# A change to a kernel

A Trainium2 kernel in Tile for eight cores. Each change is traced through the code before it is run; then its result is given, and at the end why.

## The inputs

From the reference program:

~~~python
D_MODEL = 1024
BATCH = 1
SEQ = 512
DEPTH = 2
A_HEADS = 4
A_KDIM = 128
A_VDIM = 128
A_CHUNK = 64
B_GROUPS = 4
B_GDIM = 128
B_CHUNK = 128
C_QHEADS = 8
C_KVHEADS = 2
C_HDIM = 64
C_WINDOW = 128
C_BLOCK = 128
ROPE_THETA = 500000.0
ROPE_DIM = C_HDIM // 4
N_BRANCH = 3
D_FF = 4 * D_MODEL
EPS = 1e-6
A_KW = A_HEADS * A_KDIM
A_VW = A_HEADS * A_VDIM
B_W = B_GROUPS * B_GDIM
C_QW = C_QHEADS * C_HDIM
C_KVW = C_KVHEADS * C_HDIM
BRANCH_W = A_VW
SPLIT_SIZES = (A_KW, A_VW, A_KW, A_KW, A_VW, B_W, B_W, C_QW, C_KVW, C_KVW, N_BRANCH * D_MODEL)
D_IN = sum(SPLIT_SIZES)
kernel_name = 'hybrid_hgrn2_gmlp_swa_encoder'
_drawn_inputs = setup_float32
def setup_float32(seed: int = 0) -> dict:
    key = jax.random.key(0)
    ks = jax.random.split(key, 14)
    f32 = jnp.float32
    def nrm(k, shape, scale):
        return jax.random.normal(k, shape, f32) * scale
    return {
        'x': nrm(ks[0], (BATCH, SEQ, D_MODEL), 1.0),
        'w_in': nrm(ks[1], (DEPTH, D_MODEL, D_IN), D_MODEL ** -0.5),
        'ln1': 1.0 + nrm(ks[2], (DEPTH, D_MODEL), 0.02),
        'lb_logits': nrm(ks[3], (DEPTH, 2, A_KW), 0.5),
        'a_norm': 1.0 + nrm(ks[4], (DEPTH, A_VDIM), 0.02),
        'w_s': nrm(ks[5], (DEPTH, B_GROUPS, B_CHUNK, B_CHUNK), B_CHUNK ** -0.5),
        'b_s': 1.0 + nrm(ks[6], (DEPTH, B_GROUPS, B_CHUNK), 0.1),
        'sink': nrm(ks[7], (DEPTH, C_QHEADS), 0.5),
        'w_br': nrm(ks[8], (DEPTH, N_BRANCH, BRANCH_W, D_MODEL), BRANCH_W ** -0.5),
        'w_out': nrm(ks[9], (DEPTH, D_MODEL, D_MODEL), D_MODEL ** -0.5),
        'ln2': 1.0 + nrm(ks[10], (DEPTH, D_MODEL), 0.02),
        'w_up': nrm(ks[11], (DEPTH, D_MODEL, D_FF), D_MODEL ** -0.5),
        'w_down': nrm(ks[12], (DEPTH, D_FF, D_MODEL), D_FF ** -0.5),
        'final_norm': 1.0 + nrm(ks[13], (D_MODEL,), 0.02),
    }
def setup_float32(seed=0):
    import zlib
    import numpy as np
    out = dict(_drawn_inputs(seed))
    spreads = {}
    factors = {}
    for name, (base, spread) in spreads.items():
        noise = np.random.default_rng([zlib.crc32(name.encode()), seed]).standard_normal(out[name].shape)
        drawn = base * np.exp(spread * noise) if base else spread * noise
        out[name] = jnp.asarray(drawn.astype(out[name].dtype))
    for name, factor in factors.items():
        out[name] = (out[name] * factor).astype(out[name].dtype)
    return out
def setup_inputs():
    return {k: jnp.asarray(v).astype(jnp.bfloat16) for k, v in setup_float32(0).items()}
~~~

## The kernel

This version passes the check below.

~~~python
import ml_dtypes
import numpy as np
from concourse import bass, mybir
A = mybir.AluOpType
F = mybir.ActivationFunctionType
X = mybir.AxisListType.X
BF = mybir.dt.bfloat16
F32 = mybir.dt.float32
U16 = mybir.dt.uint16
I32 = mybir.dt.int32
GROUPS = [list(range(8))]
EPS = 1e-6
ALL = ("core_a", "core_b", "hbm")
LNEXP = "natural_log_exp_and_others"
def input_shard_spec():
    return {
        "lb_logits": (None, None, ALL),
        "w_s": (None, ("core_a", "core_b"), None, None),
        "b_s": (None, ("core_a", "core_b"), None),
        "sink": (None, ALL),
        "w_up": (None, None, ALL),
        "w_down": (None, ALL, None),
    }
def _constants():
    i = np.arange(128)
    ident = np.eye(128)
    perm = np.zeros((128, 128))
    for base in (0, 64):
        for t in range(8):
            perm[base + t, base + 8 + t] = 1.0
            perm[base + 8 + t, base + t] = 1.0
    ones = np.ones((128, 128))
    r, c = i[:, None], i[None, :]
    neg = -1e30
    mask_prev = np.where(c < r, neg, 0.0)
    mask_next = np.where(c > r, neg, 0.0)
    same64, same32 = (r // 64) == (c // 64), (r // 32) == (c // 32)
    first_r, first_c = r % 32 < 16, (c // 32) % 2 == 0
    mid_f = 1.0 * (same32 & (r <= c)) - 1.0 * (same32 & first_r)
    mid_b = 1.0 * (same32 & (r >= c)) - 1.0 * (same32 & ~first_r)
    to_end_f, to_end_b = same64 & (r > c), same64 & (r < c)
    cum_f, cum_b = same64 & (r <= c), same64 & (r >= c)
    half_f = same32 & np.where(first_c, r > c, r <= c)
    half_b = same32 & np.where(first_c, r >= c, r < c)
    total = (r // 64) == np.array([0, 1, 1, 0])[None, :]
    packed = np.concatenate([ident, ones, perm, mask_prev, mask_next, mid_f, mid_b, to_end_f, to_end_b, cum_f, cum_b, half_f, half_b, total], axis=1)
    s, t = (i % 64)[:, None], (np.arange(256) % 64)[None, :]
    near = (s // 32) == (t // 32)
    diag = np.concatenate([near & (s <= t), near & (s >= t)], axis=1).astype(np.uint16)
    pos = np.arange(512, dtype=np.float64)
    inv = 500000.0 ** (-np.arange(8) * (2.0 / 16))
    ang = (pos[None, :].astype(np.float32) * inv[:, None].astype(np.float32)).astype(np.float64)
    cos = np.ones((128, 512))
    sin = np.zeros((128, 512))
    for base in (0, 64):
        cos[base : base + 8] = np.cos(ang)
        cos[base + 8 : base + 16] = np.cos(ang)
        sin[base : base + 8] = -np.sin(ang)
        sin[base + 8 : base + 16] = np.sin(ang)
    rope = np.concatenate([cos, sin], axis=1).astype(np.float32)
    return packed.astype(ml_dtypes.bfloat16), diag, rope
def kernel(tc, ins, outs):
    nc = tc.nc
    V, S, T, G = nc.vector, nc.scalar, nc.tensor, nc.gpsimd
    packed, diag, rope = _constants()
    c_packed = nc.inline_tensor(packed, name="c_packed")
    c_diag = nc.inline_tensor(diag, name="c_diag")
    c_rope = nc.inline_tensor(rope, name="c_rope")
    pid = nc.partition_id()
    par = (pid % 2) * 64
    with (
        tc.sbuf_pool(name="const", bufs=1) as cp,
        tc.sbuf_pool(name="weights", bufs=1) as wp,
        tc.sbuf_pool(name="work", bufs=1) as sp,
        tc.psum_pool(name="psum", bufs=1) as pp,
    ):
        def psum(name, main=False):
            return pp.tile([128, 512], F32, name=name, tag="main" if main else "side", bufs=5 if main else 3)
        def psum_bf(name, main=False):
            return pp.tile([128, 1024], BF, name=name, tag="main" if main else "side", bufs=5 if main else 3)
        def mm(out, lhsT, rhs, first, last, **kw):
            return T.matmul(out, lhsT=lhsT, rhs=rhs, start=first, stop=last, skip_group_check=True, **kw)
        def busy(n, src=None):
            p = psum("busy")
            for _ in range(n):
                mm(p[:], ident, xnow[0][:, 0, :] if src is None else src, True, True)
        xnow = [None]
        def bc(ap, n):
            return ap.unsqueeze(2).broadcast_to([ap.shape[0], ap.shape[1], n])
        SYNC = mybir.DependencyInfo(mybir.DependencyClass.Sync, mybir.DependencyReason.DATA)
        def after(inst, *earlier):
            for one in earlier:
                if one is not None:
                    tc.add_manual_dep(inst.ins, one.ins.name, SYNC, reason="pace")
            return inst
        def ld(out, in_, *earlier):
            return after(nc.sync.dma_start(out=out, in_=in_), *earlier)
        class Chain:
            def __init__(self, depth):
                self.depth, self.done, self.todo = depth, [], []
            def add(self, out, in_):
                self.todo.append((out, in_))
            def pump(self, n=None, anchor=None):
                n = len(self.todo) if n is None else n
                for _ in range(min(n, len(self.todo))):
                    prev = self.done[-self.depth] if len(self.done) >= self.depth else None
                    self.done.append(ld(*self.todo.pop(0), prev, anchor))
        x = ins["x"][0]
        NC = 13 * 128 + 4
        cst = cp.tile([128, NC], BF, name="cst")
        xo = sp.tile([64, 1024], BF, name="xo", tag="pr")
        ld(xo[:], x[bass.ds(pid * 64, 64), :])
        ld(cst[:, 0:256], c_packed[:, 0:256])
        ident, ones, perm = cst[:, 0:128], cst[:, 128:256], cst[:, 256:384]
        m_prev, m_next = cst[:, 384:512], cst[:, 512:640]
        MX, MY, MU, MW = [[cst[:, 640 + 256 * n + 128 * d : 768 + 256 * n + 128 * d] for d in range(2)] for n in range(4)]
        MT = [cst[:, 1664 + 2 * d : 1666 + 2 * d] for d in range(2)]
        rows0 = cp.tile([16, 128], BF, name="rows0")
        ld(rows0[:], ins["ln1"][:, :].rearrange("l (k p) -> (l k) p", p=128))
        NR = 30
        rows = cp.tile([NR, 128], BF, name="rows")
        ld(rows[0:16, :], ins["ln2"][:, :].rearrange("l (k p) -> (l k) p", p=128))
        ld(rows[16:24, :], ins["final_norm"][:].rearrange("(k p) -> k p", p=128))
        ld(rows[24:26, :], ins["lb_logits"][:, :, :].rearrange("j d k -> j (d k)"))
        ld(rows[26:28, :], ins["b_s"][:, :, :].rearrange("l g q -> (l g) q"))
        ld(rows[28:30, :], ins["a_norm"][:, :])
        sinks = cp.tile([128, 2], BF, name="sinks")
        w_in = [ins["w_in"][l].rearrange("(k p) n -> p k n", p=128) for l in range(2)]
        W = []
        for l in range(2):
            W.append(
                dict(
                    f=wp.tile([128, 8, 128], BF, name=f"wf{l}", tag="wf"),
                    q=wp.tile([128, 8, 128], BF, name=f"wq{l}", tag="wq"),
                    tm=wp.tile([128, 8, 320], BF, name=f"wtm{l}", tag="wtm"),
                    c=wp.tile([128, 8, 128], BF, name=f"wc{l}", tag="wc"),
                    gz=wp.tile([128, 8, 384], BF, name=f"wgz{l}", tag="wgz"),
                    g=wp.tile([128, 8, 512], BF, name=f"wg{l}", tag="wg"),
                    br=wp.tile([128, 12, 1024], BF, name=f"wbr{l}", tag="wbr"),
                    o=wp.tile([128, 8, 1024], BF, name=f"wo{l}", tag="wo"),
                    up=wp.tile([128, 8, 512], BF, name=f"wup{l}", tag="wup"),
                    dn=wp.tile([128, 4, 1024], BF, name=f"wdn{l}", tag="wdn"),
                    ws=wp.tile([128, 128], BF, name=f"wws{l}"),
                )
            )
        def in_parts(l):
            w, src = W[l], w_in[l]
            h, kv, p64 = (pid // 2) * 128, (pid // 4) * 64, pid * 64
            def part(dst, off, n):
                return dst, src[:, :, bass.ds(off, n)]
            return dict(
                f=[part(w["f"][:, :, 0:64], 1024 + p64, 64), part(w["f"][:, :, 64:128], 1536 + p64, 64)],
                c=[part(w["c"][:, :, 0:64], 3584 + p64, 64), part(w["c"][:, :, 64:128], 4096 + kv, 64)],
                tm=[
                    part(w["tm"][:, :, 0:128], 512 + h, 128),
                    part(w["tm"][:, :, 128:192], 3072 + p64, 64),
                    part(w["tm"][:, :, 192:256], 4224 + kv, 64),
                    part(w["tm"][:, :, 256:320], 2560 + p64, 64),
                ],
                q=[part(w["q"][:, :, 64 * d : 64 * d + 64], p64, 64) for d in range(2)],
                gz=[(w["gz"][:, :, 128 * b : 128 * b + 128], src[:, :, bass.ds(4352 + 1024 * b + pid * 128, 128)]) for b in (0, 2, 1)],
                g=[(w["g"][:, k : k + 2, :], src[:, k : k + 2, 2048:2560]) for k in range(0, 8, 2)],
            )
        def br_parts(l):
            src = ins["w_br"][l].rearrange("b (k p) n -> p (b k) n", p=128)
            return [(W[l]["br"][:, k, :], src[:, k, :]) for b in (2, 1, 0) for k in range(4 * b, 4 * b + 4)]
        def o_parts(l):
            src = ins["w_out"][l].rearrange("(k p) n -> p k n", p=128)
            return [(W[l]["o"][:, k, :], src[:, k, :]) for k in range(8)]
        def up_parts(l):
            src = ins["w_up"][l].rearrange("(k p) n -> p k n", p=128)
            return [(W[l]["up"][:, k : k + 2, :], src[:, k : k + 2, :]) for k in range(0, 8, 2)]
        def dn_parts(l):
            src = ins["w_down"][l].rearrange("(k p) n -> p k n", p=128)
            return [(W[l]["dn"][:, k, :], src[:, k, :]) for k in range(4)]
        S.preload_act_table_set(LNEXP)
        parts = in_parts(0)
        for one in parts["f"] + parts["tm"][0:2]:
            nc.scalar.dma_start(out=one[0], in_=one[1])
        for l in range(2):
            ld(sinks[:, l : l + 1], ins["sink"][l, :].unsqueeze(0).broadcast_to([128, 1]))
        rp = cp.tile([128, 1024], F32, name="rp")
        G.memset(rp[:, 0:512], 1.0)
        G.memset(rp[:, 512:1024], 0.0)
        for lo in (0, 64):
            ld(rp[lo : lo + 16, :], c_rope[lo : lo + 16, :])
        def zeros(name, shape):
            o = cp.tile(shape, BF, name=name)
            G.memset(o[:], 0.0)
            return o
        zz = zeros("zz", [128, 128])
        ycp = zeros("ycp", [128, 4, 128])
        ybp = zeros("ybp", [128, 4, 128])
        st = zeros("st", [128, 8, 128])
        qo, ko = zeros("qo", [128, 512]), zeros("ko", [128, 512])
        qz = [zeros("qzf", [128, 512]), zeros("qzb", [128, 512])]
        atd = [zeros("atf", [128, 256]), zeros("atb", [128, 256])]
        onef = cp.tile([128, 128], F32, name="onef")
        G.memset(onef[:], 1.0)
        E_ = mybir.EngineType
        fixed = tc.manual_schedule(engines={E_.PE, E_.Activation, E_.DVE, E_.Pool})
        fixed.__enter__()
        eps = cp.tile([128, 2], F32, name="eps")
        V.memset(eps[:, 0:1], EPS)
        V.memset(eps[:, 1:2], 40.0)
        forty = eps[:, 1:2]
        def rstd_exp(out, ss, scale, p=128):
            S.activation(out=out, in_=ss, func=F.Ln, scale=scale, bias=eps[0:p, 0:1])
            return S.activation(out=out, in_=out, func=F.Exp, scale=-0.5)
        xT = sp.tile([128, 8, 64], F32, name="xT0", tag="xT", bufs=2)
        tx = psum_bf("xot", True)
        for k in range(8):
            T.transpose(tx[:, 64 * k : 64 * k + 64], xo[:, 128 * k : 128 * k + 128], ident[0:64, 0:64])
        xin = tx[:, 0:512].rearrange("p (k f) -> p k f", k=8)
        vec = cp.tile([128, 46], F32, name="vec")
        t = psum_bf("rowt")
        T.transpose(t[:, 0:16], rows0[:], ident[0:16, 0:16])
        V.tensor_copy(vec[:, 0:16], t[:, 0:16])
        lnw = vec[:, 0:40].rearrange("p (w k) -> p w k", k=8)
        class Spread:
            def __init__(self, name, which, pieces):
                self.which, self.n, self.sent, self.added = which, 8 // pieces, 0, 0
                self.xn = sp.tile([128, 8, 512], BF, name="xn_" + name, tag="xn")
                self.rsx = sp.tile([128, 8, 65], F32, name="rsb_" + name, tag="rsb")
                self.rsb = self.rsx[:, :, 0:64]
                self.xw = sp.tile([128, 8, 64], BF, name="xw_" + name, tag="xw")
                self.sq = sp.tile([128, 8, 64], BF, name="sq_" + name, tag="sq")
                self.rs = sp.tile([128, 65], F32, name="rs_" + name, tag="rs")
                self.outs = [self.xn[:], self.rsx[:]]
            def cols(self, c):
                return slice(self.n * c, self.n * c + self.n)
            def piece(self, cc, sem, x_):
                sl = self.cols(self.sent)
                V.tensor_tensor(out=self.xw[:, sl], in0=x_[:, sl], in1=bc(lnw[:, self.which, sl], 64), op=A.mult)
                dst = self.xn[:, sl]
                n = cc.remote_dma_broadcast_einops(dst.rearrange("p k (r f) -> p k r f", r=8), self.xw[:, sl], remote_sem=sem, repeat="R p k f -> S p k R f")
                cc.wait_inc(sem, n, acquire=[dst])
                S.activation(out=self.sq[:, sl], in_=x_[:, sl], func=F.Square)
                self.sent += 1
            def add(self):
                if self.added == 0:
                    self.ss = psum("ss_spread")
                sl = self.cols(self.added)
                for k in range(sl.start, sl.stop):
                    mm(self.ss[:, 0:64], ones, self.sq[:, k, :], k == 0, k == 7)
                    for d in range(2):
                        mm(self.ss[64 * d : 64 * d + 64, 64:65], self.sq[:, k, :], ones[:, 0:1], False, k == 7)
                self.added += 1
            def scale(self, cc, sem):
                self.made = rstd_exp(self.rs[:], self.ss[:, 0:65], 1.0 / 1024)
                n = cc.remote_dma_broadcast_einops(self.rsx[:], self.rs[:], remote_sem=sem, repeat="R p f -> S p R f")
                cc.wait_inc(sem, n, acquire=[self.rsx[:]])
        sent = Spread("l0", 0, 2)
        with tc.collective(replica_groups=GROUPS, shared_outs=sent.outs, sems=3) as cc:
            for c in range(2):
                sent.piece(cc, cc.sems[c], xin)
                sent.add()
            sent.scale(cc, cc.sems[2])
        V.tensor_copy(xT[:], xin)
        t = psum_bf("rowt2")
        T.transpose(t[:, 0:NR], rows[:], ident[0:NR, 0:NR])
        V.tensor_copy(vec[:, 16:46], t[:, 0:NR])
        early = Chain(3)
        for one in parts["tm"][2:] + parts["q"]:
            early.add(*one)
        early.pump(anchor=sent.made)
        ld(cst[:, 256:NC], c_packed[:, 256:NC])
        for one in parts["c"]:
            early.add(*one)
        early.pump()
        m_diag = cp.tile([128, 512], U16, name="m_diag")
        ld(m_diag[:], c_diag[:, :])
        for one in parts["gz"]:
            early.add(*one)
        early.pump()
        for l in range(2):
            ld(W[l]["ws"][:], ins["w_s"][l, 0])
        early.depth = 3
        for one in parts["g"] + br_parts(0) + o_parts(0) + up_parts(0) + dn_parts(0):
            early.add(*one)
        early.pump()
        loads = early
        sm = cp.tile([128, 16], F32, name="sm")
        V.tensor_copy(sm[:, 0:2], sinks[:])
        V.tensor_scalar(out=sm[:, 2:4], in0=sm[:, 0:2], scalar1=-1.0, scalar2=None, op0=A.mult)
        lb, noml = sm[:, 4:5], sm[:, 6:7]
        V.tensor_tensor(out=lb, in0=vec[:, 40:41], in1=vec[:, 41:42], op=A.subtract)
        V.tensor_scalar(out=lb, in0=lb, scalar1=80.0, scalar2=None, op0=A.min)
        S.activation(out=lb, in_=lb, func=F.Exp)
        V.tensor_scalar(out=lb, in0=lb, scalar1=1.0, scalar2=None, op0=A.add)
        V.reciprocal(out=lb, in_=lb)
        V.tensor_scalar(out=noml, in0=lb, scalar1=1.0, scalar2=None, op0=A.subtract)
        def first_z(l, sent, c):
            w, xn = W[l], sent.xn
            if c == 0:
                sent.pz, sent.pq = psum("pz", True), psum("pq", True)
                mm(sent.pz[:], zz[0:1, :], ycp[0:1].rearrange("p i c -> p (i c)"), True, False)
            for i in range(4):
                for k in (2 * c, 2 * c + 1):
                    mm(sent.pz[:, 128 * i : 128 * i + 128], xn[:, k, 128 * i : 128 * i + 128], w["f"][:, k, :], False, k == 7)
        def first_q(l, sent, c):
            for k in (2 * c, 2 * c + 1):
                mm(sent.pq[:], W[l]["q"][:, k, :], sent.xn[:, k, :], k == 0, k == 7)
        def layer(l, sent, xT, lbB=None):
            nonlocal parts
            w = W[l]
            bs, sink, nsink, anorm = vec[:, 42 + l : 43 + l], sm[:, l : l + 1], sm[:, 2 + l : 3 + l], vec[:, 44 + l : 45 + l]
            xn, rsb, rs = sent.xn, sent.rsb, sent.rs[:, 0:64]
            xnow[0] = xn
            def f32t(name, tag=None):
                return sp.tile([128, 512], F32, name=name, tag=tag or name)
            def bft(name):
                return sp.tile([128, 512], BF, name=name)
            def quarters(ap):
                return ap.rearrange("p (i c) -> p i c", i=4)
            v8 = lambda ap: ap.rearrange("p (s f) -> p s f", s=8)
            def cols(wt, p, k0=0, k1=8):
                for k in range(k0, k1):
                    mm(p[:], wt[:, k, :], xn[:, k, :], k == 0, k == 7)
            yA = sp.tile([128, 8, 64], BF, name="yA")
            yB = sp.tile([128, 8, 64], BF, name="yB")
            yC = sp.tile([128, 8, 64], BF, name="yC")
            tg = sp.tile([128, 3, 8, 64], BF, name="tg")
            stat = sp.tile([128, 8], F32, name="stat")
            stats = sp.tile([128, 8, 8], F32, name="stats")
            rC = sp.tile([128, 8, 64], BF, name="rC")
            rG = sp.tile([128, 3, 8, 64], BF, name="rG")
            rB = sp.tile([128, 8, 64], BF, name="rB")
            rA = sp.tile([128, 8, 64], BF, name="rA")
            for c in range(2 * l, 4):
                first_z(l, sent, c)
            for c in range(2, 4 * l):
                first_q(l, sent, c)
            pz, pq = sent.pz, sent.pq
            rsT = sp.tile([128, 4], F32, name="rsT")
            for j in range(2):
                V.tensor_copy(rsT[64 * j : 64 * j + 64, :], sent.rsx[64 * j : 64 * j + 64, j::2, 64])
            qb = bft("qb")
            def q_out():
                S.activation(out=qb[:], in_=pq[:], func=F.Copy, scale=noml if l else -1.0)
            block = tc.collective(replica_groups=GROUPS, shared_outs=[stats[:], rC[:], rG[:], rB[:], rA[:]], sems=7)
            cc = block.__enter__()
            def a2a(dst, src, k):
                n = cc.remote_dma_broadcast_einops(dst, src, remote_sem=cc.sems[k], rearrange="R p S f -> S p R f")
                cc.wait_inc(cc.sems[k], n, acquire=[dst])
            tms = sp.tile([128, 4, 320], BF, name="tms")
            ptm = {}
            def token_major(i, lo=0, hi=320):
                p = ptm[i] = psum("ptm", bool(l) and i == 3)
                for k in range(8):
                    mm(p[:, lo:hi], xn[:, k, 128 * i : 128 * i + 128], w["tm"][:, k, lo:hi], k == 0, k == 7)
            def token_out(i, lo=0, hi=320):
                if (l and i >= 2) or (lo and i < 2):
                    V.tensor_scalar(out=tms[:, i, lo:hi], in0=ptm[i][:, lo:hi], scalar1=rsT[:, i : i + 1], scalar2=None, op0=A.mult)
                    return
                S.activation(out=tms[:, i, lo:hi], in_=ptm[i][:, lo:hi], func=F.Copy, scale=rsT[:, i : i + 1])
            cut_ = 192 if l == 0 else 320
            vA = tms[:, :, 0:128]
            token_major(0, 0, cut_)
            token_major(1, 0, cut_)
            token_major(2, 0, cut_)
            zc = bft("zc")
            cosr, sinr = f32t("cosr"), f32t("sinr")
            G.tensor_tensor(out=v8(cosr[:]), in0=rp[:, 0:512].rearrange("p (s f) -> p s f", s=8), in1=rsb, op=A.mult)
            G.tensor_tensor(out=v8(sinr[:]), in0=rp[:, 512:1024].rearrange("p (s f) -> p s f", s=8), in1=rsb, op=A.mult)
            e, L1 = f32t("e"), f32t("L1")
            L1b = sp.tile([128, 4, 128], BF, name="L1b")
            for i in range(4):
                sl = slice(128 * i, 128 * i + 128)
                V.tensor_scalar(out=e[:, sl], in0=pz[:, sl], scalar1=rsT[:, i : i + 1], scalar2=-40.0, op0=A.mult, op1=A.max)
            for h in range(2):
                sl = slice(256 * h, 256 * h + 256)
                S.activation(out=e[:, sl], in_=e[:, sl], func=F.Exp, scale=-1.0)
                l1b = L1b[:, 2 * h : 2 * h + 2, :]
                l1 = L1[:, sl].rearrange("p (i c) -> p i c", i=2)
                if l == 0:
                    S.activation(out=L1[:, sl], in_=e[:, sl], func=F.Ln, bias=1.0)
                    V.tensor_copy(l1b, l1)
                else:
                    le = sp.tile([128, 2, 128], F32, name="le", bufs=2)
                    V.tensor_tensor(out=le[:], in0=e[:, sl].rearrange("p (i c) -> p i c", i=2), in1=lbB[:].unsqueeze(1).broadcast_to([128, 2, 128]), op=A.mult)
                    S.activation(out=L1[:, sl], in_=e[:, sl], func=F.Ln, bias=1.0)
                    S.activation(out=le[:], in_=le[:], func=F.Ln, bias=1.0)
                    V.tensor_tensor(out=l1b, in0=l1, in1=le[:], op=A.subtract)
            rr = f32t("rr")
            S.activation(out=rr[:], in_=L1[:], func=F.Exp, scale=-1.0)
            token_out(0, 0, cut_)
            if l:
                q_out()
            kkT = bft("kkT")
            V.tensor_scalar(out=kkT[:], in0=rr[:], scalar1=1.0, scalar2=None, op0=A.subtract)
            def sums(M, name):
                p = psum(name, True)
                for i in range(4):
                    for d in range(2):
                        mm(p[64 * d : 64 * d + 64, 128 * i : 128 * i + 128], L1b[:, i, 64 * d : 64 * d + 64], M[d], True, True)
                return p
            pX = sums(MX, "pX")
            pY = psum("pY", True)
            for d in range(2):
                mm(quarters(pY[:])[:, :, 64 * d : 64 * d + 64], MY[d], L1b[:, :, 64 * d : 64 * d + 64], True, True)
            pD = psum("pD")
            for i in range(4):
                for d in range(2):
                    n = 6 - 2 * i if d else 2 * i
                    mm(pD[64 * d : 64 * d + 64, n : n + 2], L1b[:, i, 64 * d : 64 * d + 64], MT[d], True, True)
            xx = f32t("xx")
            V.tensor_scalar(out=xx[:], in0=pX[:], scalar1=80.0, scalar2=-80.0, op0=A.min, op1=A.max)
            if not l:
                token_out(1, 0, cut_)
            E2T = bft("E2T")
            S.activation(out=E2T[:], in_=pY[:], func=F.Exp, scale=-1.0)
            if l:
                token_out(1)
            if l:
                token_major(3)
            pk = psum_bf("pk", True)
            for i in range(4):
                T.transpose(pk[:, 128 * i : 128 * i + 128], kkT[:, 128 * i : 128 * i + 128], ident)
            if not l:
                token_major(3, 0, cut_)
                token_out(2, 0, cut_)
            ksT = bft("ksT")
            V.tensor_tensor(out=ksT[:], in0=kkT[:], in1=E2T[:], op=A.mult)
            if l:
                token_out(2)
                token_out(3)
            Ek, Ed, Wx, E1 = bft("Ek"), bft("Ed"), bft("Wx"), bft("E1")
            pW = sums(MW, "pW")
            S.activation(out=Ek[:], in_=xx[:], func=F.Exp)
            if not l:
                token_out(3, 0, cut_)
            dec = sp.tile([128, 8], F32, name="dec")
            S.activation(out=dec[:], in_=pD[:, 0:8], func=F.Exp, scale=-1.0)
            pS = [psum("pS0", True), psum("pS1", True)]
            def step(n):
                return pS[n % 2][:, 128 * (n // 2) : 128 * (n // 2) + 128]
            for n in range(7):
                for d in range(2):
                    i, j = divmod(7 - n if d else n, 2)
                    tk = slice(64 * j, 64 * j + 64)
                    mm(step(n)[64 * d : 64 * d + 64, :], ksT[tk, 128 * i + 64 * d : 128 * i + 64 * d + 64], vA[tk, i, :], True, True)
            S.activation(out=Wx[:], in_=pW[:], func=F.Exp, scale=-1.0)
            S.copy(st[:, 1, :], step(0))
            if l == 0:
                cols(w["q"], pq)
                q_out()
            S.activation(out=Ed[:], in_=xx[:], func=F.Exp, scale=-1.0)
            pU = sums(MU, "pU")
            S.activation(out=E1[:], in_=pU[:], func=F.Exp, scale=-1.0)
            pc = psum("pc")
            cols(w["c"], pc)
            t1, t2 = bft("t1"), bft("t2")
            av, au = tms[:, :, 128:192], tms[:, :, 256:320]
            gt = sp.tile([128, 4, 64], F32, name="gt")
            G.tensor_tensor(out=gt[:], in0=av, in1=av, op=A.mult)
            C1 = 0.044715 * 1.5957691216057308
            us = sp.tile([128, 2, 256], F32, name="us", tag="rr")
            gut = us[:, 0].rearrange("p (i c) -> p i c", i=4)
            gub = sp.tile([128, 2, 4, 64], F32, name="gub")
            gv, gu = gub[:, 0], gub[:, 1]
            kd, qd = bft("kd"), bft("qd")
            def chain(n):
                V.scalar_tensor_tensor(out=st[:, n + 1, :], in0=st[:, n, :], scalar=dec[:, n : n + 1], in1=step(n), op0=A.mult, op1=A.add)
            def half(ap, d, h):
                return ap[64 * d : 64 * d + 64, 0:512].rearrange("p (b h t) -> p b h t", h=2, t=32)[:, :, h, :]
            V.tensor_tensor(out=kd[:], in0=pk[:, 0:512], in1=Ek[:], op=A.mult)
            for d in range(2):
                V.tensor_tensor(out=half(ko, d, d), in0=half(pk, d, d), in1=half(Wx, d, d), op=A.mult)
            steps = iter(range(1, 7))
            def chain_on(now):
                if now:
                    chain(next(steps))
            for n in range(1 if l else 6):
                chain_on(True)
            for d in range(2):
                V.tensor_tensor(out=half(qo, d, 1 - d), in0=half(qb, d, 1 - d), in1=half(Wx, d, 1 - d), op=A.mult)
                chain_on(l)
            V.tensor_tensor(out=qd[:], in0=qb[:], in1=Ed[:], op=A.mult)
            chain_on(l)
            V.scalar_tensor_tensor(out=gt[:], in0=gt[:], scalar=1.0 / 0.044715, in1=av, op0=A.add, op1=A.mult)
            S.activation(out=gt[:], in_=gt[:], func=F.Exp, scale=-C1)
            chain_on(l)
            V.tensor_tensor(out=qz[0][0:64, :], in0=qb[0:64, :], in1=E1[0:64, :], op=A.mult)
            G.tensor_tensor(out=qz[1][64:128, :], in0=qb[64:128, :], in1=E1[64:128, :], op=A.mult)
            chain_on(l)
            assert next(steps, None) is None
            pO = psum("pO", True)
            for b in range(8):
                i, j = b // 2, b % 2
                mm(pO[64 * j : 64 * j + 64, 64 * i : 64 * i + 64], ko[:, 64 * b : 64 * b + 64], qo[:, 64 * b : 64 * b + 64], True, True)
            pd = [psum("pdf", True), psum("pdb", True)]
            for b in range(8):
                i, j = b // 2, b % 2
                for d in range(2):
                    ft = slice(64 * d, 64 * d + 64)
                    mm(pd[d][64 * j : 64 * j + 64, 64 * i : 64 * i + 64], kd[ft, 64 * b : 64 * b + 64], qd[ft, 64 * b : 64 * b + 64], True, True)
            poA = [psum("poA0", True), psum("poA1", True)]
            for p in poA:
                mm(p[:, 0:256], zz[0:1, :], ycp[0:1].rearrange("p i c -> p (i c)")[:, 0:256], True, False)
            S.copy(out=zc[:], in_=pc[:])
            ato = sp.tile([128, 256], BF, name="ato")
            S.copy(out=ato[:], in_=pO[:, 0:256])
            pgz, gx = {}, {}
            def gate_mm(b, k0, k1):
                if k0 == 0:
                    pgz[b] = psum("pgz")
                cols(w["gz"][:, :, 128 * b : 128 * b + 128], pgz[b], k0, k1)
            psw = psum("psw")
            mm(psw[:], perm, zc[:], True, True)
            G.tensor_tensor(out=t1[:], in0=zc[:], in1=cosr[:], op=A.mult)
            def o_part(b, lhsT, rhs, last):
                mm(poA[b % 2][:, 64 * (b // 2) : 64 * (b // 2) + 64], lhsT, rhs, False, last)
            for n in range(1, 8):
                for d in range(2):
                    b = 7 - n if d else n
                    o_part(b, st[:, n, :], qz[d][:, 64 * b : 64 * b + 64], False)
            sqv = sp.tile([128, 4, 64], F32, name="sqv")
            qh = sp.tile([64, 512], BF, name="qh")
            kh = sp.tile([64, 512], BF, name="kh")
            V.tensor_scalar(out=gt[:], in0=gt[:], scalar1=1e18, scalar2=None, op0=A.min)
            S.activation(out=gt[:], in_=gt[:], func=F.Ln, bias=1.0)
            S.activation(out=gt[:], in_=gt[:], func=F.Exp, scale=-1.0)
            G.tensor_tensor(out=gv, in0=gt[:], in1=av, op=A.mult)
            for d in range(2):
                V.copy_predicated(atd[d][:], m_diag[:, 256 * d : 256 * d + 256], pd[d][:, 0:256])
            V.tensor_tensor(out=t2[:], in0=psw[:], in1=sinr[:], op=A.mult)
            V.tensor_tensor(out=qh[:], in0=t1[0:64, :], in1=t2[0:64, :], op=A.add)
            V.tensor_tensor(out=kh[:], in0=t1[64:128, :], in1=t2[64:128, :], op=A.add)
            for b in range(8):
                i, j = b // 2, b % 2
                tk = slice(64 * j, 64 * j + 64)
                for at in (ato, atd[0], atd[1]):
                    o_part(b, vA[tk, i, :], at[tk, 64 * i : 64 * i + 64], at is atd[1])
            gate_mm(0, 0, 3)
            for j in range(2):
                V.tensor_tensor(
                    out=yA[:].rearrange("p (i j) f -> p i j f", j=2)[:, :, j, :],
                    in0=quarters(poA[j][:, 0:256]),
                    in1=rsb.rearrange("p (i j) f -> p i j f", j=2)[:, :, j, :],
                    op=A.mult,
                )
            a2a(rA[:], yA[:], 4)
            mx = sp.tile([128, 24], F32, name="mx")
            pr = sp.tile([128, 4, 384], BF, name="pr", tag="pr")
            pT = sp.tile([128, 4, 384], BF, name="pT")
            V.tensor_scalar(out=mx[:, 16:20], in0=rsT[:], scalar1=0.125, scalar2=None, op0=A.mult)
            V.tensor_scalar(out=mx[:, 20:24], in0=rsT[:], scalar1=-0.125, scalar2=None, op0=A.mult)
            spans = [(max(0, n - 1), min(3, n + 1) + 1) for n in range(4)]
            psc = {}
            for n, (lo, hi) in enumerate(spans):
                p = psc[n] = psum("psc", True)
                nk = (hi - lo) * 128
                mm(p[:, 0:nk], qh[:, 128 * n : 128 * n + 128], kh[:, 128 * lo : 128 * hi], True, False)
                if n > 0:
                    mm(p[:, 0:128], ident, m_prev, False, n == 3)
                if n < 3:
                    mm(p[:, nk - 128 : nk], ident, m_next, False, True)
            def own_gate():
                pg = psum("pg", True)
                for h in range(4):
                    for k in range(8):
                        mm(pg[:, 64 * h : 64 * h + 64], w["g"][:, k, 128 * h : 128 * h + 128], sent.xw[:, k, :], k == 0, k == 7)
                return pg
            def gate_in(b):
                gx[b] = sp.tile([128, 512], F32, name="gtmp", bufs=2)
                V.tensor_tensor(out=v8(gx[b][:]), in0=v8(pgz[b][:]), in1=rsb, op=A.mult)
            def gate_out(b):
                S.activation(out=tg[:, b], in_=v8(gx[b][:]), func=F.Tanh, scale=0.5)
            def gate_send(*which):
                for b in which:
                    a2a(rG[:, b], tg[:, b], (2, 5, 6)[b])
            def soft(n0):
                two = slice(n0, n0 + 2)
                for n in (n0, n0 + 1):
                    V.reduce_max(out=mx[:, n : n + 1], in_=psc[n][:, 0 : (spans[n][1] - spans[n][0]) * 128], axis=X)
                V.tensor_tensor(out=mx[:, 4 + n0 : 6 + n0], in0=mx[:, two], in1=mx[:, 20 + n0 : 22 + n0], op=A.mult)
                V.tensor_scalar(out=mx[:, 4 + n0 : 6 + n0], in0=mx[:, 4 + n0 : 6 + n0], scalar1=nsink, scalar2=None, op0=A.min)
                for n in (n0, n0 + 1):
                    nk = (spans[n][1] - spans[n][0]) * 128
                    S.activation(out=pr[:, n, 0:nk], in_=psc[n][:, 0:nk], func=F.Exp, scale=mx[:, 16 + n : 17 + n], bias=mx[:, 4 + n : 5 + n], accum_out=mx[:, 8 + n : 9 + n])
            def turn_p(n, eng):
                lo, hi = spans[n]
                nk = (hi - lo) * 128
                t = psum_bf("ptr", True)
                for b in range(hi - lo):
                    T.transpose(t[:, 128 * b : 128 * b + 128], pr[:, n, 128 * b : 128 * b + 128], ident)
                (S.copy if eng is S else V.tensor_copy)(out=pT[:, n, 0:nk], in_=t[:, 0:nk])
            def filler(i, k0, k1):
                if l:
                    gate_mm(0, k0, k1)
                else:
                    token_major(i, cut_, 320)
            def filler_out(i):
                if l == 0:
                    token_out(i, cut_, 320)
            wsT = sp.tile([128, 128], BF, name="wsT")
            tw = psum_bf("wst")
            T.transpose(tw[:, 0:128], W[l]["ws"][:], ident)
            S.activation(out=sqv[:], in_=gv, func=F.Square)
            S.copy(out=wsT[:], in_=tw[:, 0:128])
            soft(0)
            oa = sp.tile([128, 4, 64], F32, name="oa")
            oaf = oa[:].rearrange("p h f -> p (h f)")
            va = rA[:].rearrange("p (h two) f -> p h two f", two=2)
            sqa = sp.tile([128, 4, 64], BF, name="sqa")
            soft(2)
            filler(0, 3, 5)
            filler_out(0)
            filler(1, 5, 6)
            filler_out(1)
            V.tensor_reduce(out=stat[:, 0:4], in_=gv, axis=X, op=A.add)
            V.tensor_reduce(out=stat[:, 4:8], in_=sqv[:], axis=X, op=A.add)
            n = cc.remote_dma_broadcast_einops(stats[:], stat[:], remote_sem=cc.sems[0], repeat="R p f -> S p R f")
            cc.wait_inc(cc.sems[0], n, acquire=[stats[:]])
            G.tensor_tensor(out=oa[:], in0=va[:, :, 0, :], in1=va[:, :, 1, :], op=A.add)
            turn_p(0, V)
            turn_p(1, V)
            S.activation(out=mx[:, 12:16], in_=mx[:, 4:8], func=F.Exp, bias=sink)
            filler(2, 6, 7)
            filler_out(2)
            turn_p(2, S)
            filler(3, 7, 8)
            turn_p(3, S)
            filler_out(3)
            if l:
                gate_in(0)
            else:
                gate_mm(0, 3, 6)
            pg = own_gate()
            V.tensor_tensor(out=mx[:, 8:12], in0=mx[:, 8:12], in1=mx[:, 12:16], op=A.add)
            V.reciprocal(out=mx[:, 8:12], in_=mx[:, 8:12])
            S.activation(out=gut, in_=au, func=F.Square)
            pq_ = psum("pvo", True)
            for n, (lo, hi) in enumerate(spans):
                for b in range(lo, hi):
                    mm(pq_[:, 64 * n : 64 * n + 64], pT[:, n, 128 * (b - lo) : 128 * (b - lo) + 128], tms[:, b, 192:256], b == lo, b == hi - 1)
            zg = sp.tile([128, 256], F32, name="zg")
            V.tensor_tensor(out=quarters(zg[:]), in0=quarters(pg[:, 0:256]), in1=rs.unsqueeze(1).broadcast_to([128, 4, 64]), op=A.mult)
            V.scalar_tensor_tensor(out=gut, in0=gut, scalar=1.0 / 0.044715, in1=au, op0=A.add, op1=A.mult)
            V.tensor_tensor(out=ycp[:, :, bass.ds(par, 64)], in0=quarters(pq_[:, 0:256]), in1=bc(mx[:, 8:12], 64), op=A.mult)
            S.activation(out=us[:, 1], in_=zg[:], func=F.Exp, scale=-1.0)
            S.activation(out=us[:, 0], in_=us[:, 0], func=F.Exp, scale=-C1)
            V.tensor_scalar(out=us[:], in0=us[:], scalar1=1e18, scalar2=None, op0=A.min)
            ms = sp.tile([128, 16], F32, name="ms")
            mean, var, sq_, y = ms[:, 0:4], ms[:, 4:8], ms[:, 8:12], ms[:, 12:16]
            V.tensor_reduce(out=ms[:, 0:8], in_=stats[:].rearrange("p r c -> p c r"), axis=X, op=A.add)
            V.tensor_scalar(out=ms[:, 0:8], in0=ms[:, 0:8], scalar1=1.0 / 512, scalar2=None, op0=A.mult)
            V.tensor_tensor(out=sq_, in0=mean, in1=mean, op=A.mult)
            V.tensor_tensor(out=var, in0=var, in1=sq_, op=A.subtract)
            V.tensor_scalar(out=var, in0=var, scalar1=0.0, scalar2=None, op0=A.max)
            S.activation(out=sqa[:], in_=oa[:], func=F.Square)
            ga, gb, gc = (2, 1, None) if l else (0, 2, 1)
            gate_mm(ga, 0 if l else 6, 4 if l else 8)
            t = psum_bf("yct", True)
            for i in range(4):
                T.transpose(t[:, 128 * i : 128 * i + 128], ycp[:, i, :], ident)
            psa = psum("psa", True)
            mm(psa[:, 0:256], ones, sqa[:], True, True)
            V.tensor_copy(yC[:], v8(t[:, 0:512]))
            S.activation(out=us[:], in_=us[:], func=F.Ln, bias=1.0)
            S.activation(out=y, in_=var, func=F.Ln, bias=eps[:, 0:1])
            S.activation(out=y, in_=y, func=F.Exp, scale=-0.5)
            S.activation(out=us[:], in_=us[:], func=F.Exp, scale=-1.0)
            rsa = sp.tile([128, 256], F32, name="rsa")
            S.activation(out=rsa[:], in_=psa[:, 0:256], func=F.Ln, scale=1.0 / 128, bias=eps[:, 0:1])
            S.activation(out=rsa[:], in_=rsa[:], func=F.Exp, scale=-0.5)
            a2a(rC[:], yC[:], 1)
            G.tensor_tensor(out=gu, in0=gut, in1=au, op=A.mult)
            G.tensor_tensor(out=zg[:], in0=zg[:], in1=us[:, 1], op=A.mult)
            vn = sp.tile([128, 4, 64], BF, name="vn")
            for i in range(4):
                V.tensor_scalar(out=vn[:, i, :], in0=gv[:, i, :], scalar1=mean[:, i : i + 1], scalar2=y[:, i : i + 1], op0=A.subtract, op1=A.mult)
            if l:
                gate_mm(ga, 4, 8)
            else:
                gate_in(0)
                gate_out(0)
                ga, gb, gc = 2, 1, None
                gate_mm(ga, 0, 8)
            if l:
                gate_out(0)
            pm = psum("pm", True)
            mm(pm[:, 0:256], wsT[:], vn[:], True, True)
            gate_mm(gb, 0, 3)
            V.scalar_tensor_tensor(out=ybp[:, :, bass.ds(par, 64)], in0=pm[:, 0:256].rearrange("p (i c) -> p i c", i=4), scalar=bs, in1=gu, op0=A.add, op1=A.mult)
            t = psum_bf("ybt", True)
            for i in range(4):
                T.transpose(t[:, 128 * i : 128 * i + 128], ybp[:, i, :], ident)
            gate_mm(gb, 3, 8)
            gate_in(ga)
            gate_out(ga)
            V.tensor_copy(yB[:], v8(t[:, 0:512]))
            a2a(rB[:], yB[:], 3)
            gate_send(0, 2)
            V.tensor_tensor(out=oaf, in0=oaf, in1=zg[:], op=A.mult)
            ya = sp.tile([128, 4, 64], BF, name="ya")
            V.scalar_tensor_tensor(out=ya[:].rearrange("p h f -> p (h f)"), in0=oaf, scalar=anorm, in1=rsa[:], op0=A.mult, op1=A.mult)
            gate_in(gb)
            gate_out(gb)
            if gc:
                gate_mm(gc, 0, 8)
                gate_in(gc)
                gate_out(gc)
            gate_send(1)
            block.__exit__(None, None, None)
            def pair_sum(src, name):
                o = sp.tile([128, 4, 64], BF, name=name)
                v = src[:].rearrange("p (h two) f -> p h two f", two=2)
                V.tensor_tensor(out=o[:], in0=v[:, :, 0, :], in1=v[:, :, 1, :], op=A.add)
                return o
            yc = pair_sum(rC, "yc")
            yb = pair_sum(rB, "yb")
            mg = {}
            pbr = {}
            for b, yv in ((0, ya), (2, yc), (1, yb)):
                p = pbr[b] = psum(f"pbr{b}", True)
                for j in range(8):
                    for k in range(4):
                        mm(p[:, 64 * j : 64 * j + 64], w["br"][:, 4 * b + k, 128 * j : 128 * j + 128], yv[:, k, :], k == 0, k == 3)
            if l == 0:
                dlb = cp.tile([128, 128], F32, name="dlb")
                V.tensor_scalar(out=dlb[:], in0=ident, scalar1=lb, scalar2=None, op0=A.mult)
                plb = psum("plb")
                mm(plb[:, 0:128], onef[:], dlb[:], True, True)
                lbB = cp.tile([128, 128], F32, name="lbB")
                S.copy(out=lbB[:], in_=plb[:, 0:128])
            busy(4)
            mT = sp.tile([128, 8, 64], BF, name="mT")
            for b in (0, 2, 1):
                if b == 1:
                    V.tensor_tensor(out=mT[:], in0=mg[0][:], in1=mg[2][:], op=A.add)
                m = sp.tile([128, 8, 64], BF, name=f"mg{b}")
                V.scalar_tensor_tensor(out=m[:], in0=rG[:, b], scalar=1.0, in1=v8(pbr[b][:]), op0=A.add, op1=A.mult)
                mg[b] = m
            V.tensor_tensor(out=mT[:], in0=mT[:], in1=mg[1][:], op=A.add)
            x2 = sp.tile([128, 8, 64], F32, name="x2", tag="L1")
            xh = sp.tile([128, 8, 64], BF, name="xh")
            xa = sp.tile([128, 8, 512], BF, name="xa")
            with tc.collective(replica_groups=GROUPS, shared_outs=[xa[:]], sems=4) as cc:
                for c in range(4):
                    sl = slice(2 * c, 2 * c + 2)
                    po = psum("pout")
                    for j in range(2 * c, 2 * c + 2):
                        for k in range(8):
                            mm(po[:, 64 * (j % 2) : 64 * (j % 2) + 64], w["o"][:, k, 128 * j : 128 * j + 128], mT[:, k, :], k == 0, k == 7)
                    V.scalar_tensor_tensor(out=x2[:, sl], in0=po[:, 0:128].rearrange("p (j f) -> p j f", j=2), scalar=0.5, in1=xT[:, sl], op0=A.mult, op1=A.add)
                    V.tensor_tensor(out=xh[:, sl], in0=x2[:, sl], in1=bc(lnw[:, 2 + l, sl], 64), op=A.mult)
                    n = cc.remote_dma_broadcast_einops(
                        xa[:, sl].rearrange("p k (r f) -> p k r f", r=8), xh[:, sl], remote_sem=cc.sems[c], repeat="R p k f -> S p k R f"
                    )
                    cc.wait_inc(cc.sems[c], n, acquire=[xa[:, sl]])
            pu = [psum(f"pu{n}", True) for n in range(4)]
            sq2 = sp.tile([128, 8, 64], BF, name="sq2", tag="sq")
            S.activation(out=sq2[:], in_=x2[:], func=F.Square)
            r2 = sp.tile([128, 64], F32, name="r2")
            for c in range(4):
                for n in range(4):
                    for k in (2 * c, 2 * c + 1):
                        up_ = mm(pu[n][:], w["up"][:, k, 128 * n : 128 * n + 128], xa[:, k, :], k == 0, k == 7)
                if c == 1:
                    made = up_
                if c == 2:
                    pss = psum("pss")
                    for k in range(8):
                        mm(pss[:, 0:64], ones, sq2[:, k, :], k == 0, k == 7)
                    V.tensor_scalar(out=r2[:], in0=pss[:, 0:64], scalar1=1.0 / 1024, scalar2=EPS, op0=A.mult, op1=A.add)
                    V.reciprocal(out=r2[:], in_=r2[:])
            hh = sp.tile([128, 4, 512], BF, name="hh", tag="pr")
            for n in range(4):
                rl = sp.tile([128, 512], BF, name="rl", tag="le", bufs=2)
                S.activation(out=rl[:], in_=pu[n][:], func=F.Relu)
                V.tensor_tensor(out=hh[:, n, :], in0=rl[:], in1=rl[:], op=A.mult)
            if l == 0:
                parts = in_parts(1)
                for key in ("f", "q", "tm", "c"):
                    for one in parts[key]:
                        loads.add(*one)
                loads.pump(anchor=made)
            x3 = sp.tile([128, 8, 64], F32, name="x3", tag="xT", bufs=2)
            rda = sp.tile([128, 4, 8, 128], BF, name="rda")
            S.preload_act_table_set(LNEXP)
            nxt = Spread("l1", 1, 4) if l == 0 else None
            if nxt:
                nxt.lbB = lbB
            block = tc.collective(replica_groups=GROUPS, shared_outs=[rda[:]] + (nxt.outs if nxt else []), sems=9 if nxt else 4)
            cc = block.__enter__()
            def finish(c):
                psr = psum("psr", True)
                for r in range(8):
                    mm(psr[:, 0:128], ident, rda[:, c, r, :], r == 0, r == 7)
                sl = slice(2 * c, 2 * c + 2)
                V.tensor_tensor(out=x3[:, sl], in0=psr[:, 0:128].rearrange("p (j f) -> p j f", j=2), in1=r2[:].unsqueeze(1).broadcast_to([128, 2, 64]), op=A.mult)
                V.tensor_tensor(out=x3[:, sl], in0=x3[:, sl], in1=x2[:, sl], op=A.add)
            def down(c):
                dsend = sp.tile([128, 8, 2, 64], BF, name=f"ds{c}", tag="gtmp", bufs=2)
                p = [psum("pdn"), psum("pdn")]
                order = [(jj, k) for k in range(4) for jj in range(2)] if c == 0 else [(jj, k) for jj in range(2) for k in range(4)]
                for jj, k in order:
                    j = 2 * c + jj
                    mm(p[jj][:], w["dn"][:, k, 128 * j : 128 * j + 128], hh[:, k, :], k == 0, k == 3)
                for jj in range(2):
                    (S.copy if jj else V.tensor_copy)(out=dsend[:, :, jj, :], in_=p[jj][:].rearrange("p (s f) -> p s f", s=8))
                n = cc.remote_dma_broadcast_einops(rda[:, c], dsend[:].rearrange("p s j f -> p s (j f)"), remote_sem=cc.sems[c], rearrange="R p S f -> S p R f")
                cc.wait_inc(cc.sems[c], n, acquire=[rda[:, c]])
            for c in range(3):
                down(c)
            if nxt:
                finish(0)
                nxt.piece(cc, cc.sems[4], x3)
                down(3)
                finish(1)
                nxt.piece(cc, cc.sems[5], x3)
                finish(2)
                nxt.piece(cc, cc.sems[6], x3)
                first_z(1, nxt, 0)
                nxt.add()
                finish(3)
                nxt.piece(cc, cc.sems[7], x3)
                nxt.add()
                first_q(1, nxt, 0)
                nxt.add()
                nxt.add()
                first_z(1, nxt, 1)
                first_q(1, nxt, 1)
                nxt.scale(cc, cc.sems[8])
                block.__exit__(None, None, None)
                for one_ in parts["g"] + parts["gz"] + br_parts(1) + o_parts(1) + up_parts(1) + dn_parts(1):
                    loads.add(*one_)
                loads.pump(anchor=nxt.made)
                return nxt, x3
            ft = [psum_bf("fint0"), psum_bf("fint1")]
            pss = psum("fss")
            xw = sp.tile([128, 8, 64], BF, name="xw_fin", tag="xw")
            sq = sp.tile([128, 8, 64], BF, name="sq_fin", tag="sq")
            def turn(c):
                for k in (2 * c, 2 * c + 1):
                    mm(pss[0:64, 0:1], sq[:, k, :], ones[:, 0:1], k == 0, k == 7)
                    T.transpose(ft[c % 2][0:64, 128 * k : 128 * k + 128], xw[:, k, :], ident)
            for c in range(4):
                if c == 1:
                    down(3)
                    block.__exit__(None, None, None)
                finish(c)
                if c:
                    turn(c - 1)
                sl = slice(2 * c, 2 * c + 2)
                V.tensor_tensor(out=xw[:, sl], in0=x3[:, sl], in1=bc(lnw[:, 4, sl], 64), op=A.mult)
                S.activation(out=sq[:, sl], in_=x3[:, sl], func=F.Square)
            turn(3)
            rf = sp.tile([64, 1], F32, name="rf")
            rstd_exp(rf[:], pss[0:64, 0:1], 1.0 / 1024, 64)
            fo = sp.tile([64, 4, 256], BF, name="fo", tag="e")
            fa = wp.tile([64, 4, 8, 256], BF, name="fa", tag="wbr")
            with tc.collective(replica_groups=GROUPS, shared_outs=[fa[:]], sems=4) as cc:
                for c in range(4):
                    piece = ft[c % 2][0:64, 256 * c : 256 * c + 256]
                    if c % 2:
                        S.activation(out=fo[:, c, :], in_=piece, func=F.Copy, scale=rf[:])
                    else:
                        V.tensor_scalar(out=fo[:, c, :], in0=piece, scalar1=rf[:], scalar2=None, op0=A.mult)
                    n = cc.remote_dma_broadcast_einops(fa[:, c], fo[:, c, :], remote_sem=cc.sems[c], repeat="R p f -> S p R f")
                    cc.wait_inc(cc.sems[c], n, acquire=[fa[:, c]])
            for c in range(4):
                ld(outs[0][0][:, 256 * c : 256 * c + 256].rearrange("(r p) f -> p r f", r=8), fa[:, c])
        sent, x3 = layer(0, sent, xT)
        layer(1, sent, x3, sent.lbB)
        fixed.__exit__(None, None, None)
~~~

## The check

Each version is built for the chip and then run in the instruction-level simulator with its race detector on. The run must end, and the outputs must be finite and agree with the reference within bounds. A version can fail by a data race, a semaphore race, a deadlock, NaN or inf, wrong values, a read of memory that it has not written, or a refusal by the build. The simulator fills memory that was never written with NaN and refuses most reads of bytes that still belong to an earlier tile. Tile gives a tile its slot at its first write; tiles of one tag take their slots in the order in which the code first writes them, while other ready work may be reordered; a deadlock over slots is found when the kernel is built. The race detector takes semaphore waits and drains, with what follows from them, as order. Queue order serves between TensorE's matmuls and transposes, except in the row-tile case below; on another engine it does not order a compute instruction's write after an earlier compute instruction's read, whatever the distance. It also counts as data races, when nothing orders them, two engines on one PSUM bank and 32-partition quadrant, reads included; two matmuls from different row tiles of one tiling mode into one bank and quadrant; and two Pool instructions in which different Q7 cores both read or both write the same 16 partitions, the cores being counted from each operand's start partition. A wait on an engine's compute instruction covers its earlier compute instructions. Most reads of SBUF or PSUM bytes last written under another tensor's name are refused, padding included.

## Change 1, to the kernel above

~~~diff
--- before.py
+++ after.py
@@ -1,6 +1,7 @@
 import ml_dtypes
 import numpy as np
 from concourse import bass, mybir
+from concourse.replica_groups import PhysicalAddress, get_dma_mask_from_physical, logical_to_physical_core_id
 A = mybir.AluOpType
 F = mybir.ActivationFunctionType
 X = mybir.AxisListType.X
@@ -851,18 +852,33 @@
             rf = sp.tile([64, 1], F32, name="rf")
             rstd_exp(rf[:], pss[0:64, 0:1], 1.0 / 1024, 64)
             fo = sp.tile([64, 4, 256], BF, name="fo", tag="e")
-            fa = wp.tile([64, 4, 8, 256], BF, name="fa", tag="wbr")
-            with tc.collective(replica_groups=GROUPS, shared_outs=[fa[:]], sems=4) as cc:
+            fa = wp.tile([64, 2, 8, 512], BF, name="fa", tag="wbr")
+            with tc.collective(replica_groups=GROUPS, shared_outs=[fa[:]], sems=2) as cc:
                 for c in range(4):
                     piece = ft[c % 2][0:64, 256 * c : 256 * c + 256]
                     if c % 2:
                         S.activation(out=fo[:, c, :], in_=piece, func=F.Copy, scale=rf[:])
                     else:
                         V.tensor_scalar(out=fo[:, c, :], in0=piece, scalar1=rf[:], scalar2=None, op0=A.mult)
-                    n = cc.remote_dma_broadcast_einops(fa[:, c], fo[:, c, :], remote_sem=cc.sems[c], repeat="R p f -> S p R f")
-                    cc.wait_inc(cc.sems[c], n, acquire=[fa[:, c]])
-            for c in range(4):
-                ld(outs[0][0][:, 256 * c : 256 * c + 256].rearrange("(r p) f -> p r f", r=8), fa[:, c])
+                for arm in tc.SwitchCoreId([E_.Pool]):
+                    me = arm.logical % 8
+                    chip = [logical_to_physical_core_id(arm.logical - me + r, arm.node_id_4) for r in range(8)]
+                    masks = [get_dma_mask_from_physical(one, chip[0]) for one in chip]
+                    to = PhysicalAddress.from_phys(chip[0], node_id=arm.node_id_4)
+                    for h in range(2):
+                        cc.remote_dma(
+                            fa[:, h, me, :],
+                            fo[:, 2 * h : 2 * h + 2, :].rearrange("p c f -> p (c f)"),
+                            remote_sem=cc.sems[h],
+                            pid=to.pnc,
+                            routing_id=to.rid,
+                            dma_engine_mask=masks[me],
+                        )
+                    if me == 0:
+                        for h in range(2):
+                            cc.wait_inc(cc.sems[h], sum(m.bit_count() for m in masks), acquire=[fa[:, h]])
+            for h in range(2):
+                ld(outs[0][0][:, 512 * h : 512 * h + 512].rearrange("(r p) f -> p r f", r=8), fa[:, h])
         sent, x3 = layer(0, sent, xT)
         layer(1, sent, x3, sent.lbB)
         fixed.__exit__(None, None, None)
~~~

### Trace

1. Hunks.
- Import hunk: adds `PhysicalAddress`, `get_dma_mask_from_physical` and `logical_to_physical_core_id`.
- `fa` changes from `[64, 4, 8, 256]` to `[64, 2, 8, 512]`, with tag `wbr` kept. `sems` goes from 4 to 2.
- The broadcast per piece and its `wait_inc` on every core are removed.
- `tc.SwitchCoreId([E_.Pool])` is added, with two `cc.remote_dma` calls per arm aimed at `chip[0]`, and with the `wait_inc` calls under `if me == 0`.
- The output loads go from four of 256 columns to two of 512, and stay outside the switch.

2. Space. The old `fa` has 4*8*256*2 = 16384 bytes per partition, and the new one has 2*8*512*2 = 16384. The `wbr` slot is sized by `[128, 12, 1024]` bf16, which is 24576 bytes. The size does not move, so no space total changes.

3. Is the source indexing right? `fo` is `[64, 4, 256]`. For h=0, `fo[:, 0:2, :]` flattened as `p (c f)` gives 512 contiguous columns, 0 to 511. For h=1 the slice is `fo[:, 2:4, :]`, columns 512 to 1023. The destination `fa[:, h, me, :]` is `[64, 512]`, the same shape, 1024 bytes per partition. With me=0 it fills r=0 and with me=7 it fills r=7, so the eight senders write disjoint places.

4. Is the store right on a core whose `fa` is full? `outs[0][0][:, 512 * h : 512 * h + 512].rearrange("(r p) f -> p r f", r=8)` has p=64, r=8, f=512, and `fa[:, h]` is `[64, 8, 512]`. Row 64*r+p comes from core r, which loaded `x[bass.ds(pid * 64, 64), :]`. The values would be right there, h=0 and h=1 alike.

5. Are all four pieces of `fo` written before the sends? c=0 and c=2 come from the Vector engine, c=1 and c=3 from the Scalar engine, all traced before the switch. The DMA for h=0 reads pieces 0 and 1, and that for h=1 reads pieces 2 and 3. These are read-after-write dependencies on a tile, from which the semaphores are generated. `piece` reads `ft[c % 2]` exactly as before, so the PSUM accesses are unchanged: c=0 and c=2 in `ft[0]` are read by Vector, c=1 and c=3 in `ft[1]` by Scalar.

6. Does the semaphore count match on the receiver? Sender r uses `masks[me]`, which for it is the mask from `chip[r]` to `chip[0]`. The receiver waits for `sum(m.bit_count() for m in masks)`, over all eight senders, itself included. If each participating DMA engine posts one increment, the total matches for `cc.sems[0]` and again for `cc.sems[1]`. The Trainium skill's page "DMA: Bandwidth & Descriptors" says each participating engine ends with an increment that lands after its data, which fits this form. How `remote_dma` counts is not in the printed lines. Since h=0 and h=1 have separate semaphores, increments of one cannot fill the other's wait.

7. Where do the bytes go? `to = PhysicalAddress.from_phys(chip[0], node_id=arm.node_id_4)` does not depend on `me`, apart from `arm.logical - me`, which is the group's first core. For arm.logical=0, me=0, the target is core 0. For arm.logical=3, me=3, `arm.logical - me` is 0 and the target is again core 0. For arm.logical=7 the target is core 0. No arm sends to any other core. So core 0's `fa` receives all eight r places, and the `fa` of cores 1 to 7 receives none.

8. Do cores 1 to 7 leave their `fa` alone, then? The two stores are
`for h in range(2): ld(outs[0][0][:, 512 * h : ...]..., fa[:, h])`.
They stand at function level, after the `with` block and outside any arm. `ld` is `nc.sync.dma_start`, with no test on `pid`. Every core issues both. On core 3, for example, the store for h=0 reads `fa[:, 0]`, 64 partitions by 8192 bytes.

9. What is in those bytes on core 3? `fa` has tag `wbr` in pool `wp`, whose `bufs` is 1. The slot was last filled by `br_parts(1)`, which writes `W[1]["br"][:, k, :]` for k from 0 to 11, all 24576 bytes per partition. `fa` covers the first 16384 of them. In the passing version every core's `fa` was overwritten by the `S p R f` broadcast before its store. Now no instruction on core 3, and no remote write into it, touches them under the name `fa`. `shared_outs=[fa[:]]` declares the buffer but in the printed lines moves no data. The bytes still belong to the layer-1 branch weights.

10. Could a wait hold those cores back? `wait_inc` and its `acquire` are only in the arm with me=0. Cores 1 to 7 have nothing to wait for, so their stores go ahead after the collective's close. There is no hang, because their own semaphores are never awaited. The read simply runs on stale bytes, which the check refuses. If it were let through, bf16 weights of `w_br` would go into the outputs of seven cores.

11. Remaining places. On core 0, remote writes into the `wbr` slot must follow its last branch matmuls. The collective's entry guards the same slot and pool as before, and the four-way form relied on it too; the new target is the same tile in `shared_outs`. The Pool engine now runs a switch within `tc.manual_schedule`, and whether the builder accepts a `wait_inc` that only one arm issues is not shown. Neither the DMA into SBUF nor the DMA out of SBUF meets a PSUM rule. No compute instruction on Pool is added.

12. Weighing. The indexing, the sizes and the receiver's count hold for core 0. The fault is on the other seven cores. They store `fa` to their output unconditionally, while only core 0's copy is ever filled, and the slot still holds `W[1]["br"]`. That is met on every schedule when the first output store of such a core runs. A builder refusal of the one-armed wait would come earlier but nothing printed supports it, and wrong values would come later than the refused read. The forecast is a refused read of another tile's data.

Verdict before the run: it reads memory that it has not written, or goes out of bounds (chance of passing: 12 in 100).

### Result

The version read memory that it had not written, or went out of bounds.

~~~text
concourse.bass_interp.WorkerFailure: Worker process crashed during simulation: 2 (exit code 1), 3 (exit code 1), 4 (exit code 1), 5 (exit code 1), 6 (exit code 1), 8 (exit code 1)
Worker 2 raised RuntimeError: Attempt to read data for sbuf tensor fa_2295 (id: 220) accessed memory that's potentially conflicting with
- wbr1_143 (line 140, id: 28)
(The other workers' errors are in this exception's `raised`, and on stderr.)
~~~

## Trying a fix

Steps 8 and 9 found it: worker 2's message names `fa_2295` reading bytes of `wbr1_143`, the `wbr` slot's branch weights, in the unconditional output stores. Only `chip[0]` receives data, so the stores belong under `if me == 0`, on the Pool queue that the switch covers.

~~~diff
--- before.py
+++ after.py
@@ -878,6 +878,5 @@
                         for h in range(2):
                             cc.wait_inc(cc.sems[h], sum(m.bit_count() for m in masks), acquire=[fa[:, h]])
-            for h in range(2):
-                ld(outs[0][0][:, 512 * h : 512 * h + 512].rearrange("(r p) f -> p r f", r=8), fa[:, h])
+                            G.dma_start(out=outs[0][0][:, 512 * h : 512 * h + 512].rearrange("(r p) f -> p r f", r=8), in_=fa[:, h])
         sent, x3 = layer(0, sent, xT)
         layer(1, sent, x3, sent.lbB)
~~~

Cores 1 to 7 no longer read `fa`, and each store on core 0 waits for its own arm's count through `acquire`. No space total moves. The risks are an output left unwritten on seven cores, if the check compares every core's copy, a DMA that only one arm issues on Pool, and a receiver count that the first fault hid. The first weighs most. Chance of passing: 55 in 100.

The patched version passed the check.

The run confirms that the check accepts an output stored by the first core alone; the patched version was not run on a chip. The patch cures the fault: the seven other cores no longer read `fa`, and each store follows its own arm's count. It keeps the gather into one core and the two 512-column stores. It gives up the store on `nc.sync` and the output copies of the seven other cores.

## Why change 1 failed

The rule is the check's own: most reads of bytes that still belong to an earlier tile are refused, the output store's read of `fa` here included. Before the change, the `repeat="R p f -> S p R f"` broadcast filled every core's `fa`, which made the unconditional stores sound.

The count announced under `if me == 0` does not protect them. A read after the join waits for the largest count over the arms, and the join pads the other arms up to it, so the wait is met there without any data.

By the code, a chip would store branch weights from seven cores. Whether that harms the result depends on whether their outputs are used or share memory with the first core's, which is not printed and not run.

The trace in hindsight. The forecast was right, and steps 7 to 9 decided it. Step 10 is false where it says "Cores 1 to 7 have nothing to wait for" and that their semaphores "are never awaited": a read after the join waits for the largest count over the arms, and the join pads theirs up to it. The absence of a hang stands, for that reason. Step 6 left the counting of `remote_dma` open and step 11 the one-armed `wait_inc`; the patched version keeps both and passes, which settles them for the check. Step 11's guard on entry to the slot rested on unprinted builder behaviour.

To carry over. When an all-core broadcast becomes a send to one core, check that every core that later reads its receive buffer has had those bytes written, by the send or otherwise; a wait padded at the join of the arms brings no data.
